# A change to a kernel

A Trainium2 kernel in raw Bass. Each change is traced through the code before it is run; then its result is given, and at the end why.

## The inputs

From the reference program:

~~~python
D_MODEL = 2048
BATCH = 1
SEQ = 256
DEPTH = 1
GRID_W = 64
CTX_LEN = 256
D_MIX = D_MODEL
D_ATTN = D_MIX // 2
D_RWKV = D_MIX - D_ATTN
HEAD_DIM = 64
N_HEADS_A = D_ATTN // HEAD_DIM
N_KV_HEADS = 4
GQA_GROUP = N_HEADS_A // N_KV_HEADS
WINDOW = 128
BLOCK = 128
BAND = BLOCK + 2 * WINDOW
ROPE_BASE = 10000.0
RWKV_HEAD = 64
N_HEADS_R = D_RWKV // RWKV_HEAD
D_DECAY_LORA = max(32, int(round(1.8 * D_RWKV ** 0.5 / 32)) * 32)
D_AAA_LORA = max(32, int(round(1.8 * D_RWKV ** 0.5 / 32)) * 32)
D_GATE_LORA = max(32, int(round(0.6 * D_RWKV ** 0.8 / 32)) * 32)
D_FF = -(-(8 * D_MODEL) // (3 * 256)) * 256
NORM_EPS = 1e-6
LNX_EPS = 64e-5
MASK_VALUE = -1e30
ATTN_SPLITS = (D_ATTN, N_KV_HEADS * HEAD_DIM, N_KV_HEADS * HEAD_DIM)
RWKV_SPLITS = (D_RWKV, D_RWKV, D_RWKV, D_DECAY_LORA, D_DECAY_LORA, D_AAA_LORA, D_AAA_LORA, D_GATE_LORA)
D_IN_ATTN = sum(ATTN_SPLITS)
D_IN_RWKV = sum(RWKV_SPLITS)
D_IN = D_IN_ATTN + D_IN_RWKV
F32 = jnp.float32
DEPTH_2 = 2
def setup_inputs(seed=0):
    out = dict(first_inputs(seed))
    for name, value in second_inputs(seed + 1).items():
        if name != "x":
            out[name + "_2"] = value
    return out
def setup_inputs(seed=0):
    import zlib
    import numpy as np
    out = dict(_drawn_inputs(seed))
    spreads = {}
    factors = {'attn_sink': 8.0,
     'k_a': 4.019,
     'lnx_g': 7.203,
     'lnx_b': 8.0,
     'norm_b_2': 8.0,
     'mem_norm_g_2': 8.0,
     'kv_norm_g_2': 8.0,
     'final_norm_g_2': 2.727}
    for name, (base, spread) in spreads.items():
        noise = np.random.default_rng([zlib.crc32(name.encode()), seed]).standard_normal(out[name].shape)
        drawn = base * np.exp(spread * noise) if base else spread * noise
        out[name] = jnp.asarray(drawn.astype(out[name].dtype))
    for name, factor in factors.items():
        out[name] = (out[name] * factor).astype(out[name].dtype)
    return out
~~~

## The kernel

This version passes the check below. Parts that the changes do not touch are left out, as marked.

~~~python
import itertools
from collections import Counter
from contextlib import ExitStack
import numpy as np
import concourse.bass as bass
from concourse import mybir
F32 = mybir.dt.float32
F32R = mybir.dt.float32r
ALU = mybir.AluOpType
ACT = mybir.ActivationFunctionType
AX = mybir.AxisListType
MUL, ADD, SUB, MAX = ALU.mult, ALU.add, ALU.subtract, ALU.max
# ... lines 13 to 18 left out
SEMAPHORES = (
# ... lines 20 to 31 left out
    + ["pre_mm", "pre_s", "pre_v", "pre_g", "inv_mm", "inv_v", "adv_mm", "adv_s", "adv_v"]
# ... lines 33 to 47 left out
def weight_stream():
# ... lines 49 to 51 left out
    for i, w in enumerate((f"mem{lay}", n, kg) for lay in range(2) for n in range(8) for kg in range(4)):
# ... lines 53 to 55 left out
    for kg, before in enumerate(BESIDE_NORM):
# ... lines 57 to 68 left out
    for k0, k1 in ((0, 4), (4, 8), (8, 11)):
        if k0 == 0:
            in_turns("ffn1", 0, "ffn3", 0)
        for j in range(max(1, 2 * k0), 2 * k1):
            for i, w in enumerate((name, j, kg) for name in ("ffn1", "ffn3") for kg in range(4)):
# ... lines 74 to 95 left out
    for j, (name, nt, kg) in enumerate(names):
# ... lines 97 to 103 left out
EARLY_LOADS = {GATE + i: (2 + i, free) for i, free in enumerate((
    ("pre_mm", (7, "L")), ("pre_v", (7, "bh")), ("inv_mm", (7, 5, 1, "T1")), ("inv_mm", (7, 5, 1, "T1"))))}
# ... lines 106 to 157 left out
class Program:
    own_sem = None
    end_sem = None
    def __init__(self, mem, io, out, sems, table, e=None):
        self.A, self.io, self.out, self.sems, self.table = mem.__getitem__, io, out, sems, table
# ... lines 163 to 165 left out
        self.ps = self.A("ps")
        self.names()
    def sig(self, name, key, by=1):
        self.count[name] += by
        if self.live:
            assert self.table[name, key] == self.count[name], (name, key)
        else:
            assert (name, key) not in self.table, (name, key)
            self.table[name, key] = self.count[name]
        return self.sems[name]
    def wait_ge(self, name, key):
        if not self.live:
            return
        v = self.table[name, key]
        if v > self.seen.get(name, 0):
            self.seen[name] = v
            self.e.wait_ge(self.sems[name], v)
# ... lines 183 to 196 left out
    def bank(self, b, name, key):
        pass
    def X(self, b):
        return self.ps[:, 4 + b, :]
    def G(self, b):
        return self.ps[:, b, :]
    def pair(self, b):
        return self.ps[:, b:b + 2, :].rearrange("p b n -> p (b n)")
# ... lines 205 to 207 left out
    def names(self):
        A = self.A
# ... lines 210 to 213 left out
        self.xt, self.mix, self.mod, self.sc, self.sc16 = A("x"), A("mix"), A("mod"), A("sc"), A("sc16")
# ... lines 215 to 242 left out
        self.rwc = A("rwc")
        self.joint = {n: A(n).rearrange("p (x c n) -> p x c n", x=2, c=8) for n in
                      ("lw", "t", "u", "Pinv", "T1", "R", "U", "Z")}
        self.PP = A("PP").rearrange("p (x c n) -> p x c n", x=2, c=8)
        self.sets = []
        for p in range(2):
            q = {n: A(n + str(p)).rearrange("p (x c n) -> p x c n", x=2, c=8) for n in
                 ("ar", "AKA", "btok", "ktok", "vtok", "Xt", "X", "BT")}
            for n, v in (("arr", A("kk")), ("AKAr", self.kT), ("BTr", self.vT)):
                q[n] = v[:, :, 128 * p:128 * p + 128].rearrange("p c (x n) -> p x c n", x=2)
            self.sets.append(q)
        self.backward_v = fc(self.wdad[:, 0, :])
# ... lines 255 to 268 left out
    def schedule(self):
# ... lines 270 to 281 left out
        both = [(fb, 0, "B", 128 * fb, "both", 0) for fb in range(2)]
# ... lines 283 to 314 left out
        for n, g in enumerate(outs):
# ... lines 316 to 319 left out
        for part, (k0, k1) in enumerate(((0, 4), (4, 8), (8, 11))):
# ... lines 321 to 355 left out
        before = None
# ... lines 357 to 412 left out
        at = T * (R % 2) if R >= 10 else 0
# ... lines 414 to 424 left out
    def gemm(self, name, nt, kgs, outs, frees, ev, w=256, kbase=0):
# ... lines 426 to 430 left out
        for b, at in enumerate(job.banks):
            self.bank(at, "ev_" + frees[0], (job.key, b if frees[1:] else 0))
        begun = set()
        kgs = list(kgs)
        for at, kg in enumerate(kgs):
# ... lines 436 to 448 left out
    def low(self, job):
        return self.ps[:, job.banks[0]:job.banks[0] + 2, T:2 * T]
    def high(self, job):
        return self.ps[:, job.banks[0]:job.banks[0] + 2, 0:T]
# ... lines 453 to 480 left out
    ev_shift2 = ev_kA = ev_vA = ev_q = rotate_q = ev_r = ev_gd = ev_mem = ev_x = glu_gate = swiglu = nothing
    reload_x = reload_x2 = begin_retention = begin_dilated = end = nothing
    normed = attn = no_steps
    def norm_in_place(self, which, r):
        yield from range(16)
    def take(self):
        self.pairs_taken += 1
        return 2 * (self.pairs_taken % 2)
    pairs_taken = 0
    def chunks(self, n):
        return n, 3 - n if n < 4 else 11 - n
    def tokens(self, n, first=0):
        f, b = (64 * (ck - first) for ck in self.chunks(n))
        return slice(f, f + 64), slice(b + 63, b - 1 if b else None, -1)
    def prepare(self, n):
        self.pre_lw(n, self.take())
        yield
        self.pre_ab(n, self.take())
        yield
        self.pre_decay(n, self.take())
        yield
        self.pre_kd(n)
        yield
        self.pre_kh(n)
        yield
        self.pre_v(n, self.take())
        yield
        self.pre_k(n, self.take())
        yield
        self.pre_b(n, self.take())
        yield
        self.pre_bt(n, self.take())
# ... lines 513 to 519 stand in the diff
        if n >= 4:
            self.pre_btr(n, self.take())
            yield
            self.pre_akr(n, self.take())
            yield
    def last_pre(self, n):
        return (n, "akr" if n >= 4 else "ak")
    def last_adv(self, n):
        return (n, "Z" if n < 7 else "Y")
    def advance(self, n):
        k = self.take()
        self.adv_av(n, k)
        yield
        self.adv_r(n, k)
        yield
        self.adv_u(n, self.take())
        yield
        if n >= 4:
            k = self.take()
            self.adv_yz(n, k)
            yield
            self.adv_y(n, k)
            yield
        if n < 7:
            self.adv_z(n, self.take())
            yield
    def woven(self, n):
        adv, pre = self.advance(n), self.preps[n + 2]
        next(adv)
        yield
        next(adv)
        yield
        if next(pre, "end") != "end":
            yield
        for _ in range(2):
            if next(pre, "end") != "end":
                yield
            if next(adv, "end") != "end":
                yield
        for _ in adv:
            yield
            if next(pre, "end") != "end":
                yield
# ... lines 563 to 576 stand in the diff
        for c in range(8):
            self.bonus_a(c, self.take())
            yield
            self.bonus_k(c)
            yield
            self.bonus_v(c, self.take())
            yield
    def even(self, v, lv):
# ... lines 585 to 590 stand in the diff
        self.fr = self.fence()
        self.preps = [self.prepare(n) for n in range(8)] + [self.bonus(), iter(())]
        rest(self.preps[0])
        run_all((self.preps[1], 1), (self.invert(0), 1))
        for n in range(8):
            run_all((self.woven(n), 1), (self.invert(n + 1) if n < 7 else iter(()), 1))
    def rwkv_out(self, outs):
        self.f1 = self.fence()
        assert self.f1 == RWKV_DONE
        self.out_begin()
        self.gate = len(TILES)
        self.split_mix(("att", 0), "HA", 0, 4, 0)
        self.split_ahead(self.i - AHEAD)
        self.split_mix(("att", 4), "HA", 4, 4, 4)
        self.split_ahead()
        finished = chain(alternate(*[self.out_mean(p) for p in range(4)]), *[self.out_rest(c) for c in range(8)])
        run_all((finished, 2), (chain(*[limited(g, 2) for g in outs[:4]]), 1))
    bonus_begin = bonus_a = bonus_k = bonus_v = nothing
    def key_norms(self):
        yield from range(10)
    def key_scales(self):
        yield from range(8)
    def out_mean(self, p):
        yield from range(3)
    rwkv_lora = rwkv_load = rwkv_begin = out_begin = split_mix = nothing
    out_rest = no_steps
    pre_lw = pre_ab = pre_decay = pre_v = pre_kd = pre_kh = pre_k = pre_b = pre_bt = pre_x = pre_xt = pre_ak = pre_btr = pre_akr = nothing
    adv_av = adv_r = adv_u = adv_z = adv_yz = adv_y = inv_t1 = inv_x = inv_xt = nothing
    def tile(self, name, nt, kind, acts, finish):
        m = self.m2
        self.m2 += 1
        return m, self.then_rotate(self.gemm(name, nt, range(4), self.halved(kind, acts), "v2" if finish[:3] == "rot" else "v",
                                             lambda j: self.finish(finish, j, m)))
    def then_rotate(self, g):
        for i, _ in enumerate(g):
# ... lines 626 to 657 left out
        for tiles, after in groups:
# ... lines 659 to 668 left out
        before = None
        for tiles, after in groups:
# ... lines 671 to 748 left out
def fc(ap):
    return ap.rearrange("p (c n) -> p c n", c=8)
def fc16(ap):
    return ap.rearrange("p (c n) -> p c n", c=16)
def bc(ap, n, m):
    return ap.unsqueeze(1).to_broadcast([128, n, m])
def bcol(ap, n, m):
    return ap.unsqueeze(2).to_broadcast([128, n, m])
SL = [slice(64 * c, 64 * c + 64) for c in range(8)]
HALF = (slice(0, 64), slice(64, 128))
class Tensor(Program):
# ... lines 760 to 763 left out
    def bank(self, b, name, key):
        if b in self.leaves:
            self.wait_ge(*self.leaves[b])
        self.leaves[b] = (name, key)
    def squares(self, r):
        yield
        self.bank(6, "root_s", r)
# ... lines 771 to 783 left out
    def ada_tile(self, t):
# ... lines 785 to 787 left out
        if t.kg == 0:
            self.bank(b, "mod_v", nt)
        self.wait_ge("silu_v", "sc16")
        self.wait_ge(f"raw{t.j % NRAW}", t.j)
        for g in range(4):
            k = 4 * t.kg + g
            m = self.e.matmul(self.G(b)[32 * g:32 * g + 32, 0:256], self.sc16[:, 32 * k:32 * k + 32], raw[:, g, :],
                              start=(t.kg == 0), stop=(t.kg == 3), skip_group_check=True)
        m.then_inc(self.sig("ada_mm", t.a), 1)
    def ada_sum(self, nt):
        self.wait_ge("part_s", nt)
        part = self.part(nt)
        for fb in range(2):
            m = self.e.matmul(self.G(self.ada_bank(nt))[:, 256 + 2 * fb:258 + 2 * fb], part[:, 128 * fb:128 * fb + 128], self.cst("sel", 2),
                              start=True, stop=True, skip_group_check=True)
        m.then_inc(self.sig("ada_end", nt), 1)
    def products(self, t, job, outs, w, kg, begun, final):
# ... lines 805 to 807 left out
        for kc in range(4):
            for n, (bi, off, kind, c0, acts, tb) in enumerate(outs):
# ... lines 810 to 819 left out
                if kc == 0 and not begun and job.key in PACED:
                    self.e.matmul(self.G(job.banks[bi])[:, 0:256], self.ident, self.cst("ident", 256), start=True, stop=True, skip_group_check=True)
# ... lines 822 to 840 left out
                for m, (o, x, y) in enumerate(pairs):
                    p = self.e.matmul(o, x, y, start=bi not in begun, stop=final and kc == 3 and m == len(pairs) - 1, skip_group_check=True)
                    begun.add(bi)
        p.then_inc(self.sig("mm", t.n), 1)
    def rope_product(self, R, raw, rot):
        b = self.rope_bank(R)
        if R < 10:
            self.bank(b, "rope_v", (R, "sin"))
        elif R % 2 == 0:
            self.bank(b, "rope_v", (R + 1, "sin"))
# ... lines 851 to 860 left out
    def attn(self):
        def scores(j):
            c, qb = divmod(j, 2)
            for half, r in enumerate(HALF):
                self.bank(4 + half, "at_v", (j, "mask"))
# ... lines 866 to 868 left out
            for half, r in enumerate(HALF):
                m = self.e.matmul(self.X(half), self.qT[r, c, 128 * qb:128 * qb + 128], self.kA[r, c // 4, :], start=True, stop=True)
            m.then_inc(self.sig("at_mm", (j, "s")), 1)
        def transposes(j, half):
            p = self.pbuf[j % 2][:, half, :]
            self.bank(6, "at_s", (j, half, "pt"))
# ... lines 875 to 878 left out
        def products(j):
            c, qb = divmod(j, 2)
            if qb == 0:
                self.bank(7, "at_s", (c, "out"))
# ... lines 883 to 885 left out
            for k in range(4):
                for half, r in enumerate(HALF):
# ... lines 888 to 905 left out
    def key_norms(self):
        squares = self.A("sq2")
        self.bank(2, "kk_v", "max")
# ... lines 909 to 917 left out
    def key_scales(self):
        squares = self.A("sq")
        for c in range(8):
            self.bank(c % 2, "kk_v", ("kk", c))
# ... lines 922 to 926 left out
    def bonus_a(self, c, k):
        aup = self.A("aup")
        self.bank(k, "out_s", (c, "th"))
        self.bank(k + 1, "out_s", (c, "th"))
        for d, h in enumerate(HALF):
            m = self.e.matmul(self.ps[:, k + d, 0:256], aup[h, 128 * c:128 * c + 128], self.wdad[h, 1, 256:512],
                              start=True, stop=True, skip_group_check=True)
        m.then_inc(self.sig("out_mm", (c, "a")), 1)
    def bonus_v(self, c, k):
        gup, gup2 = self.A("gup"), self.A("gup2")
        self.bank(k, "out_s", (c, "gate"))
        self.bank(k + 1, "out_v", (c, "bonus"))
        o = self.ps[:, k, 0:256]
        self.wait_ge("ld_gup", 1)
        self.wait_ge("ev_v", (("w_gd", 0, 0), ("g", 1)))
        self.e.matmul(o, gup[:, 128 * c:128 * c + 128], self.gd[:, 0, :], start=True, stop=False)
        self.e.matmul(o, gup2[96:128, 128 * c:128 * c + 128], self.gd[96:128, 1, :], start=False, stop=True).then_inc(self.sig("out_mm", (c, "gate")), 1)
        self.wait_ge("out_v", (c, "rk3"))
        self.e.matmul(self.ps[:, k + 1, 0:256], self.blk, self.rk[:, c % 4, :], start=True, stop=True).then_inc(self.sig("out_mm", (c, "rk")), 1)
    def two_banks(self, k, name, key):
        self.bank(k, name, key)
        self.bank(k + 1, name, key)
        return self.ps[:, k:k + 2, :].rearrange("p x (c n) -> p x c n", c=8)
    def pre_lw(self, n, k):
        wup, wd = self.A("wup"), self.A("lora")[:, 0, 64 * n:64 * n + 64]
        self.wait_ge("kk_s", "lora")
        self.wait_ge("ld_rwkv", 3)
        self.two_banks(k, "pre_v", (n, "lw1"))
        for j in range(2):
            for h in HALF:
                m = self.e.matmul(self.ps[h, k + j, :], wd[h, :], wup[h, 512 * j:512 * j + 512], start=True, stop=True)
        m.then_inc(self.sig("pre_mm", (n, "lw")), 1)
    def pre_ab(self, n, k):
# ... lines 960 to 975 stand in the diff
            for s, r in enumerate(HALF):
                for d, h in enumerate(HALF):
                    m = self.e.matmul(o[h, s, c, :], lhs(r, s, d, c), rhs(r, s, d, c), start=True, stop=True)
        m.then_inc(self.sig(name, key), 1)
    def unit(self, r, s, d, c):
        return self.ident[r, r]
    def pre_v(self, n, k):
        v = self.vT[:, :, 64 * n:64 * n + 64], self.backward_v
        for c in range(4):
            self.wait_ge("ev_v", (("w_v", c, 0), 1))
        self.wait_ge("pre_s", (n, "vb"))
        o = self.two_banks(k, "pre_s", (n, "vt"))
        self.by_feature(o, lambda r, s, d, c: v[d][r, c, :], self.unit, "pre_mm", (n, "v"))
    def pre_k(self, n, k):
        kh = self.joint["t"]
        o = self.two_banks(k, "pre_s", (n, "kt"))
        self.wait_ge("pre_v", (n, "kh"))
        self.by_feature(o, lambda r, s, d, c: kh[r, d, c, :], self.unit, "pre_mm", (n, "k"))
    def pre_b(self, n, k):
        bh = self.joint["u"]
        o = self.two_banks(k, "pre_s", (n, "btok"))
        self.wait_ge("pre_v", (n, "bh"))
        self.by_feature(o, lambda r, s, d, c: bh[r, d, c, :], self.unit, "pre_mm", (n, "b"))
    def pre_bt(self, n, k):
        bh, ar = self.joint["u"], self.sets[n % 2]["ar"]
        o = self.two_banks(k, "pre_v", (n, "BT"))
        self.wait_ge("pre_v", (n, "ar1"))
        self.by_feature(o, lambda r, s, d, c: bh[r, d, c, :], lambda r, s, d, c: ar[r, d, c, :], "pre_mm", (n, "bt"))
    def pre_x(self, n, k):
# ... lines 1005 to 1010 stand in the diff
        self.by_feature(o, lambda r, s, d, c: kh[r, d, c, :], lambda r, s, d, c: ar[r, d, c, :], "pre_mm", (n, "ak"))
    def pre_btr(self, n, k):
        bh, arr = self.joint["u"], self.sets[n % 2]["arr"]
        o = self.two_banks(k, "pre_v", (n, "BTr"))
        self.wait_ge("pre_v", (n, "arr1"))
        self.by_feature(o, lambda r, s, d, c: bh[r, d, c, :], lambda r, s, d, c: arr[r, d, c, :], "pre_mm", (n, "btr"))
    def pre_akr(self, n, k):
# ... lines 1018 to 1058 stand in the diff
        self.wait_ge("pre_v", (n, "AKA"))
# ... lines 1060 to 1067 stand in the diff
        if n:
            self.wait_ge("adv_mm", (n, "AV"))
# ... lines 1070 to 1088 stand in the diff
            for d, h in enumerate(HALF):
                for s, r in enumerate(HALF):
                    m = self.e.matmul(o[r, d, c, :], lhs[h, s, c, :], rhs[h, s, c, :], start=first and c == 0, stop=last, skip_group_check=True)
        return m
    def adv_z(self, n, k):
        q = self.sets[n % 2]
        o = self.two_banks(k, "adv_v", (n, "z1" if n else "z"))
        self.wait_ge("pre_s", (n, "kt"))
        self.by_token(o, q["ktok"], q["vtok"], True, False)
        self.wait_ge("pre_s", (n, "btok"))
        self.wait_ge("adv_s", (n, "U"))
        self.by_token(o, q["btok"], self.joint["U"], False, True).then_inc(self.sig("adv_mm", (n, "Z")), 1)
    def adv_yz(self, n, k):
        q, Z = self.sets[n % 2], self.joint["Z"]
        self.y_out = o = self.two_banks(k, "adv_s" if n < 6 else "adv_v", (n, "y"))
        self.wait_ge("pre_v", (n, "arr1"))
        for c in range(8):
            for d in range(2):
                for r in HALF:
                    m = self.e.matmul(o[r, d, c, :], Z[r, d, c, :], q["arr"][r, d, c, :], start=c == 0, stop=False, skip_group_check=True)
        m.then_inc(self.sig("adv_mm", (n, "YZ")), 1)
    def adv_y(self, n, k):
        q, o = self.sets[n % 2], self.y_out
        self.wait_ge("adv_mm", (n, "YZ"))
        self.wait_ge("pre_v", (n, "AKAr"))
        self.by_token(o, q["vtok"], q["AKAr"], False, False)
        self.wait_ge("adv_s", (n, "U"))
        self.by_token(o, self.joint["U"], q["BTr"], False, True).then_inc(self.sig("adv_mm", (n, "Y")), 1)
    def out_mean(self, p):
        y = self.yT[:, 2 * p:2 * p + 2, :].rearrange("p c n -> p (c n)")
        self.wait_fence(self.f1)
        self.bank(4 + p, "out_s", (p, "rt"))
        self.e.matmul(self.X(p), self.blk, y, start=True, stop=True).then_inc(self.sig("out_mm", (p, "m")), 1)
# ... lines 1122 to 1132 left out
    def add_squares(self):
        (r, n), self.sums = self.sums, None
        if n == 0:
            self.bank(4, "root_s", r + (r == 4))
        self.wait_ge("sq_s", (r, n))
        sq = self.work4[4 + n % 3]
        for c in range(2):
            m = self.e.matmul(self.X(0)[:, 0:T], self.ones, sq[:, c, :], start=(n == 0 and c == 0), stop=(n == 7 and c == 1), skip_group_check=True)
        if r == 4:
            self.wait_ge("sq_s", (5, n))
            for c in range(2):
                m = self.e.matmul(self.X(0)[:, T:2 * T], self.ones, sq[:, 2 + c, :], start=False, stop=(n == 7 and c == 1), skip_group_check=True)
# ... lines 1145 to 1161 left out
    def mem_head(self, h, mk, mv, mq, mg, ch):
# ... lines 1163 to 1165 left out
        self.bank(4, "mh_s", (h, "p"))
# ... lines 1167 to 1174 left out
        self.bank(5, "mh_s", (h, "pt"))
# ... lines 1176 to 1182 left out
        self.bank(6, "mh_v", (h, "mix"))
# ... lines 1184 to 1191 left out
    def ret_head(self, h, mq, mk, mv, mg, c, last):
# ... lines 1193 to 1195 left out
        self.bank(4, "rh_v", (h, "s"))
# ... lines 1197 to 1202 left out
        self.bank(5, "rh_v", (h, "o"))
# ... lines 1204 to 1211 left out
        self.bank(6, "rh_s", (h, "rt"))
# ... lines 1213 to 1217 left out
    def dil_head(self, ms, c, h, last):
        at = lambda m: self.ring[m % len(self.ring)]
        qs, ks, vs = ([at(m) for m in ms[3 * i:3 * i + 3]] for i in range(3))
        ob = h % 2
        self.bank(4 + ob, "dh_v", (h, "mix"))
        for m in ms[0:6]:
            self.wait_tile(m)
        for qb in range(2):
# ... lines 1226 to 1229 left out
            for x in banks:
                self.bank(x, "dh_v", (u, "m"))
# ... lines 1232 to 1235 left out
            for x in banks:
                self.bank(x, "dh_s", (u, "pt"))
# ... lines 1238 to 1252 left out
class Scalar(Program):
# ... lines 1254 to 1259 left out
    def squares(self, r):
        src = (self.m32, self.mix[:, 0:16, :], self.xt)[r]
# ... lines 1262 to 1272 left out
    def root(self, r):
        bank, group = (self.X(2), 3) if r < 3 else (self.X(0), 7)
# ... lines 1275 to 1277 left out
        self.rooted(self.rst[r % 2], bank[:, 0:T], 1.0 / 2048, 0).then_inc(self.sig("root_s", r), 1)
# ... lines 1279 to 1326 left out
    def rope_raw(self, R, bank, off, w, scale, key):
        if R >= 4:
            self.wait_ge("rope_v", (R - 4, "add"))
        self.act(self.tm[R % 4], self.G(bank)[:, off:off + w], ACT.Copy, scale=scale).then_inc(self.sig("ev_s", key), 1)
# ... lines 1331 to 1362 left out
    def attn(self):
        def context(j):
# ... lines 1365 to 1369 left out
            self.act(self.pbuf[j % 2][:, :, 256:512], self.ps[:, 4:6, 256:512], ACT.Copy).then_inc(self.sig("at_s", (j, "c")), 1)
# ... lines 1371 to 1407 left out
    def rwkv_load(self):
        self.wait_ge("mod_v", LATE - 1)
        self.e.dma_start(self.A("aup"), self.io["a_up"]).then_inc(self.sig("ld_rwkv", 0, 16), 16)
        self.wait_ge("at_mm", (15, "o"))
        self.wait_ge("at_v", (15, "mask"))
        self.wait_ge("rope_v", (9, "add"))
        for i, (dst, name) in enumerate((("rwc", "rwkv_c"), ("wup", "w_up"), ("w0r", "w0"))):
            self.e.dma_start(self.A(dst), self.io[name]).then_inc(self.sig("ld_rwkv", i + 1, 16), 16)
    def rwkv_lora(self):
        self.wait_ge("ev_v", (("w_wa", 0, 0), 1))
        self.wait_ge("mod_v", LATE - 1)
        f, b = (self.wdad[h].rearrange("p l (o n) -> p l o n", o=2) for h in HALF)
        to_f, to_b = (self.A("lora")[h].rearrange("p l (o n) -> p l o n", o=2) for h in HALF)
# ... lines 1421 to 1426 left out
    def key_norms(self):
# ... lines 1428 to 1434 left out
        inverse = self.A("inv")
# ... lines 1436 to 1439 left out
    def key_scales(self):
        inverse = self.A("inv")
        self.wait_ge("mm", self.used["HA"])
        for c in range(8):
            self.wait_ge("kk_v", "rc")
            self.act(self.A("sq")[:, c, :].rearrange("p (b h n) -> p b h n", b=4, h=2),
                     inverse[:, :, c, :].unsqueeze(3).to_broadcast([128, 4, 2, 64]), ACT.Copy).then_inc(self.sig("kk_s", ("wide", c)), 1)
            yield
    def bonus_begin(self):
        self.wait_ge("pre_mm", (7, "lw"))
# ... lines 1450 to 1452 left out
        self.wait_ge("pre_mm", (7, "ab"))
        self.wait_ge("pre_v", (7, "arr1"))
        self.wait_ge("inv_mm", (6, 5, 1, "xt"))
    def bonus_a(self, c, k):
# ... lines 1457 to 1459 left out
        for d in range(2):
            at = 32 + 8 * d + c
            self.act(self.th[:, c % 2, d, :], self.ps[:, k + d, 0:256], ACT.Tanh, bias=self.cols[:, at:at + 1],
# ... lines 1463 to 1467 left out
    def bonus_v(self, c, k):
        self.wait_ge("out_mm", (c, "gate"))
        self.act(self.A(f"gate{c // 4}")[:, c % 4, :], self.ps[:, k, 0:256], ACT.Copy).then_inc(self.sig("out_s", (c, "gate")), 1)
# ... lines 1471 to 1475 left out
    def pre_lw(self, n, k):
        lw = self.A("lw")
        self.wait_ge("pre_v", (n, "lw1"))
        self.act(lw, lw, ACT.Tanh, scale=0.5).then_inc(self.sig("pre_s", (n, "lw0")), 1)
        self.wait_ge("pre_s", (n, "lw0"))
        self.act(lw, lw, ACT.Identity, scale=-0.5 * DECAY, bias=self.A("hk")[:, 16:17]).then_inc(self.sig("pre_s", (n, "lw")), 1)
    def pre_ab(self, n, k):
        t = self.A("t")
        if n:
            self.wait_ge("pre_mm", (n - 1, "v"))
# ... lines 1486 to 1488 left out
    def pre_decay(self, n, k):
        L = self.ps[:, k:k + 2, :].rearrange("p x (c n) -> p x c n", c=8)
        self.wait_ge("pre_mm", (n, "L"))
        if n:
            self.wait_ge("pre_v", (n - 1, "bh"))
        self.act(self.joint["Pinv"], L, ACT.Exp, scale=-1.0).then_inc(self.sig("pre_s", (n, "Pinv")), 1)
# ... lines 1495 to 1497 left out
    def pre_v(self, n, k):
        self.wait_ge("pre_mm", (n, "v"))
        self.wait_done(n)
        self.act(self.A(f"vtok{n % 2}"), self.pair(k), ACT.Copy).then_inc(self.sig("pre_s", (n, "vt")), 1)
    def pre_k(self, n, k):
        self.wait_ge("pre_mm", (n, "k"))
        self.act(self.A(f"ktok{n % 2}"), self.pair(k), ACT.Copy).then_inc(self.sig("pre_s", (n, "kt")), 1)
    def pre_b(self, n, k):
        self.wait_ge("pre_mm", (n, "b"))
# ... lines 1507 to 1517 left out
    def adv_y(self, n, k):
        if n < 6:
            self.wait_ge("adv_mm", (n, "Y"))
            for d, tx in enumerate(self.tokens(n, 4)):
                self.act(self.yT[:, :, tx], fc(self.ps[:, k + d, :]), ACT.Copy).then_inc(self.sig("adv_s", (n, "y" if d else "y0")), 1)
# ... lines 1523 to 1555 left out
    def reload_x(self):
        self.wait_fence(self.f2)
        self.e.dma_start(self.xt, self.io["xT"]).then_inc(self.sig("ld_x2", 0, 16), 16)
        self.e.dma_start(self.silu_in, self.io["c_rows"]).then_inc(self.sig("ld_c2", 0, 16), 16)
    def ev_x(self, job, n, gate, r):
# ... lines 1561 to 1565 left out
        self.act(self.work4[4 + n % 3][:, 0:2, :], self.xt[:, 2 * n:2 * n + 2, :], ACT.Square).then_inc(self.sig("sq_s", (r, n)), 1)
        if r == 4:
            for c in range(2):
                at = 2 * n + c
                self.act(self.work4[4 + n % 3][:, 2 + c, :], self.xt[:, at, :], ACT.Square,
# ... lines 1571 to 1601 left out
        at = 8 * lay + n
# ... lines 1603 to 1656 left out
    def begin_dilated(self):
        self.wait_fence(self.f8)
        self.e.dma_start(self.io["x_keep"], self.xt).then_inc(self.sig("st_x", 0, 16), 16)
# ... lines 1660 to 1677 left out
    def reload_x2(self):
        self.wait_fence(self.f9)
        self.e.dma_start(self.xt, self.io["x_keep"]).then_inc(self.sig("ld_x3", 0, 16), 16)
class Vector(Program):
    own_sem, end_sem = "own_v", "end_v"
    def tt(self, out, a, b, op):
        return self.e.tensor_tensor(out, a, b, op)
# ... lines 1685 to 1691 left out
    def begin(self):
# ... lines 1693 to 1697 left out
        self.e.tensor_copy(self.sc16.rearrange("p (k n) -> p k n", n=16),
                           self.sc.unsqueeze(2).to_broadcast([128, 32, 16])).then_inc(self.sig("silu_v", "sc16"), 1)
# ... lines 1700 to 1707 left out
    def normed(self, k, r, dst):
        gain = {0: self.cst("mem_g", 16), 1: self.gs[:, 16:32], 2: self.gs[:, 0:16], 3: self.gs[:, 0:16], 4: self.gs[:, 16:32],
                5: self.cst("norm_b", 16), 6: self.cst("kv_g", 16)}[k]
        src = {0: self.m32, 1: self.mix}.get(k, self.xt)
# ... lines 1712 to 1766 left out
    def ada_sum(self, nt):
        dst = self.mod[:, 4 * nt:4 * nt + 4].rearrange("p (f t) -> p f t", t=2)
        src = self.G(self.ada_bank(nt))[:, 256:260].rearrange("p (f t) -> p f t", t=2)
        b = self.cst("ada_b", 96)[:, 2 * nt:2 * nt + 2].unsqueeze(2).to_broadcast([128, 2, 2])
# ... lines 1771 to 1780 left out
        for t, at in ((0, 0), (1, 16)):
# ... lines 1782 to 1827 left out
    def attn(self):
        negative = self.gs[:, 16:32]
        def scores(j):
# ... lines 1831 to 1836 left out
            self.tt(p[:, :, 0:256], self.ps[:, 4:6, 0:256], bc(self.amask[:, qb, :], 2, 256), ADD).then_inc(self.sig("at_v", (j, "mask")), 1)
            self.wait_ge("at_v", (j, "mask"))
# ... lines 1839 to 1880 left out
    def key_norms(self):
        inverse = self.A("inv").rearrange("p b c h -> p (b c h)")
# ... lines 1883 to 1897 left out
    def bank16(self, k):
        return self.pair(k).rearrange("p (c n) -> p c n", c=16)
    def mask(self, at, n):
        return self.rwc[:, at:at + 64].unsqueeze(1).to_broadcast([128, n, 64])
# ... lines 1902 to 1904 left out
    def pre_lw(self, n, k):
# ... lines 1906 to 1909 left out
        self.wait_ge("pre_mm", (n, "lw"))
        if n:
            self.wait_ge("pre_mm", (n - 1, "L"))
        self.tt(self.A("lw"), self.pair(k), self.A("w0r"), ADD).then_inc(self.sig("pre_v", (n, "lw1")), 1)
    def pre_ab(self, n, k):
        self.wait_ge("pre_mm", (n, "ab"))
        if n:
            self.wait_ge("pre_mm", self.last_pre(n - 1))
        self.tt(self.x16(self.joint["t"]), self.bank16(k), bcol(self.cst("a0", 16), 16, 64), ADD).then_inc(self.sig("pre_v", (n, "ab1")), 1)
    def pre_decay(self, n, k):
        t, u, kk, tk = self.joint["t"], self.joint["u"], self.A("kk"), self.tokens(n)
# ... lines 1921 to 1923 left out
    def pre_kd(self, n):
        t, t16, tk = self.joint["t"], self.x16(self.joint["t"]), self.tokens(n)
        self.wait_ge("pre_v", (n, "u1"))
        self.stt(t16, t16, -1.0, bcol(self.A("hk")[:, 0:16], 16, 64), ADD, MUL).then_inc(self.sig("pre_v", (n, "tb")), 1)
        self.wait_ge("pre_v", (n, "tb"))
        for d in range(2):
            self.stt(t[:, d], t[:, d], 1.0, self.kT[:, :, tk[d]], ADD, MUL).then_inc(self.sig("pre_v", (n, f"kd{d}")), 1)
    def pre_kh(self, n):
        t, u, Pinv = self.A("t"), self.A("u"), self.A("Pinv")
        self.wait_ge("pre_v", (n, "kd1"))
        self.wait_ge("pre_s", (n, "Pinv"))
        self.tt(t, t, Pinv, MUL).then_inc(self.sig("pre_v", (n, "kh")), 1)
        self.stt(u, u, -0.5, Pinv, MUL, MUL).then_inc(self.sig("pre_v", (n, "bh")), 1)
    def pre_v(self, n, k):
        ar, kk, tk = self.sets[n % 2]["ar"], self.A("kk"), self.tokens(n)
        self.wait_ge("pre_s", (n, "PP"))
        self.wait_done(n)
        for d in range(2):
            self.tt(ar[:, d], self.PP[:, d, :, 0:64], kk[:, :, tk[d]], MUL).then_inc(self.sig("pre_v", (n, f"ar{d}")), 1)
        if n >= 2:
            self.wait_ge("adv_v", (n - 2, "z"))
        self.e.tensor_copy(self.pcs[n % 2], self.x16(self.PP)[:, :, 64]).then_inc(self.sig("pre_v", (n, "pc")), 1)
    def pre_k(self, n, k):
        if n >= 4:
            tx = self.tokens(n, 4)
            for c in range(4):
                self.wait_ge("ev_v", (("w_r", c, 0), 0))
            for d in range(2):
                self.tt(self.sets[n % 2]["arr"][:, d], self.PP[:, d, :, 1:65], self.rT[:, :, tx[d]], MUL).then_inc(self.sig("pre_v", (n, f"arr{d}")), 1)
    def pre_bt(self, n, k):
        self.wait_ge("pre_mm", (n, "bt"))
        self.tt(fc16(self.A(f"BT{n % 2}")), self.bank16(k), self.mask(448, 16), MUL).then_inc(self.sig("pre_v", (n, "BT")), 1)
    def pre_x(self, n, k):
        X = fc16(self.A(f"X{n % 2}"))
        self.wait_ge("pre_mm", (n, "x"))
# ... lines 1959 to 1967 stand in the diff
        self.wait_ge("pre_mm", (n, "ak"))
        self.tt(fc16(self.A(f"AKA{n % 2}")), self.bank16(k), self.mask(448, 16), MUL).then_inc(self.sig("pre_v", (n, "AKA")), 1)
    def pre_btr(self, n, k):
        self.wait_ge("pre_mm", (n, "btr"))
        for s in range(2):
            self.tt(self.sets[n % 2]["BTr"][:, s], fc(self.ps[:, k + s, :]), self.mask(512, 8), MUL).then_inc(
                self.sig("pre_v", (n, "BTr" if s else "BTr0")), 1)
    def pre_akr(self, n, k):
        self.wait_ge("pre_mm", (n, "akr"))
# ... lines 1977 to 1995 stand in the diff
            self.wait_ge("adv_s", (5, "y"))
            for d, tx in enumerate(self.tokens(n, 4)):
                y = self.yT[:, :, tx]
                self.tt(y, y, fc(self.ps[:, k + d, :]), ADD).then_inc(self.sig("adv_v", (n, "y" if d else "y0")), 1)
    def adv_z(self, n, k):
        Z, z16, pc = self.A("Z"), fc16(self.A("Z")), bcol(self.pcs[n % 2], 16, 64)
        self.wait_ge("adv_mm", (n, "Z"))
        if n == 0:
            self.wait_ge("pre_v", (n, "pc"))
            self.tt(z16, self.bank16(k), pc, MUL).then_inc(self.sig("adv_v", (n, "z")), 1)
        else:
            self.tt(Z, Z, self.pair(k), ADD).then_inc(self.sig("adv_v", (n, "z1")), 1)
            self.wait_ge("adv_v", (n, "z1"))
            self.tt(z16, z16, pc, MUL).then_inc(self.sig("adv_v", (n, "z")), 1)
    def bonus_begin(self):
        self.wait_ge("inv_mm", (6, 5, 1, "T1"))
    def bonus_a(self, c, k):
        rk = self.rk[:, c % 4, :]
        self.wait_ge("out_s", (c, "th"))
        if c >= 4:
            self.wait_ge("out_mm", (c - 4, "rk"))
        self.tt(rk, self.th[:, c % 2, 0, :], self.th[:, c % 2, 1, :], ADD).then_inc(self.sig("out_v", (c, "rk0")), 1)
    def bonus_k(self, c):
        rk, rkc = self.rk[:, c % 4, :], self.cst("r_k", 8)[:, c:c + 1]
        self.wait_ge("out_s", (c, "rk1"))
        self.tt(rk, rk, self.kT[:, c, 256:512], MUL).then_inc(self.sig("out_v", (c, "rk2")), 1)
        self.wait_ge("out_v", (c, "rk2"))
        self.stt(rk, rk, rkc, self.rT[:, c, :], MUL, MUL).then_inc(self.sig("out_v", (c, "rk3")), 1)
    def bonus_v(self, c, k):
        self.wait_ge("out_mm", (c, "rk"))
        self.tt(self.rT[:, c, :], self.ps[:, k + 1, 0:256], self.vT[:, c, 256:512], MUL).then_inc(self.sig("out_v", (c, "bonus")), 1)
# ... lines 2027 to 2052 left out
    def ev_x(self, job, n, gate, r):
# ... lines 2054 to 2061 left out
        for fb, part, key in parts:
            c = 2 * n + fb
            self.wait_x(c)
            if gate is None:
                t = self.tt(self.xt[:, c, :], self.xt[:, c, :], part, ADD)
            else:
                t = self.stt(self.xt[:, c, :], part, self.mods[:, gate, 0, c:c + 1], self.xt[:, c, :], MUL, ADD)
# ... lines 2069 to 2101 left out
    def norm_in_place(self, which, r):
        gain = self.cst(("final1", "final2")[which], 16)
        self.wait_ge("rms_v", r)
        for c in range(16):
            self.wait_x(c)
            self.stt(self.xt[:, c, :], self.xt[:, c, :], gain[:, c:c + 1], self.rst[r % 2], MUL, MUL).then_inc(self.sig("fin_v", (which, c)), 1)
# ... lines 2108 to 2166 left out
    def ret_head(self, h, mq, mk, mv, mg, c, last):
# ... lines 2168 to 2181 left out
        self.tt(o, self.X(1).rearrange("p (c n) -> p c n", c=2), rr.unsqueeze(1).to_broadcast([128, 2, 256]), MUL).then_inc(
# ... lines 2183 to 2208 left out
    def tt(self, out, a, b, op):
        return self.e.tensor_tensor(out, a, b, op)
# ... lines 2211 to 2269 left out
class Sync(Program):
    def schedule(self):
        A, io = self.A, self.io
# ... lines 2273 to 2275 left out
        quarters = {start + 4 * q: (dst, src, name, q) for start, dst, src, name in
                    ((20, self.mix[:, 0:16, :], "ctxT", "ld_ctx"), (52, self.xt, "xT", "ld_x")) for q in range(4)}
# ... lines 2278 to 2300 left out
        for c in range(0, 16, 4):
            self.wait_ge("fin_v", (1, c + 3))
            self.e.dma_start(self.out[:, c:c + 4, :], self.xt[:, c:c + 4, :]).then_inc(self.sig("st_out", c, 16), 16)
# ... lines 2304 to 2316 left out
def memory(nc, base):
    m = {}
    def at(name, off, shape, dt=F32):
        m[name] = nc.alloc_sbuf_tensor_at(name, [128, *shape], dt, offset=base + off)[:]
# ... lines 2321 to 2329 left out
    for i, n in enumerate(("hbh", "hbl", "hah", "hal")):
# ... lines 2331 to 2341 left out
    at("rwc", c, [704])
# ... lines 2343 to 2356 left out
    for i, n in enumerate(("Xt1", "btok1", "lw", "Pinv", "X1", "BT1", "ktok1", "AKA1", "ar1", "vtok1", "T1", "R", "U", "Z")):
        at(n, 4 * i * K, [1024])
    for i, n in enumerate(("t", "u", "ar0", "X0")):
        at(n, hal + 4 * i * K, [1024])
    for i, n in enumerate(("vtok0", "btok0")):
        at(n, hbh + 8 * K + 4 * i * K, [1024])
    for i, n in enumerate(("BT0", "Xt0", "ktok0", "AKA0")):
        at(n, hbl + 4 * i * K, [1024])
    at("aup", mx + 16 * K, [1024])
# ... lines 2366 to 2372 left out
    at("inv", c - 6144, [4, 8, 2])
# ... lines 2374 to 2381 left out
def bass_program(nc, io, out):
    with ExitStack() as ctx:
# ... lines 2384 to 2386 left out
        mem["ps"] = ctx.enter_context(nc.psum_tensor("ps", [128, 8, 512], F32))[:]
# ... lines 2388 to 2396 left out
def tables():
# ... lines 2398 to 2421 left out
    inv = (f(1.0) / (f(10000.0) ** np.linspace(0.0, 1.0, 64, dtype=f))).astype(f)
    ang = (t.astype(f)[None, :] * inv[p % 64][:, None]).astype(f)
# ... lines 2424 to 2442 left out
def tiled(w, width=256):
    k, n = w.shape
    return np.ascontiguousarray(w.reshape(k // 512, 4, 128, n // width, width).transpose(3, 0, 2, 1, 4))
def kernel(**inputs):
# ... lines 2447 to 2483 left out
    for name, a in arrays.items():
        a = np.ascontiguousarray(a)
        feed[f"in_{name}"] = a
        io[name] = nc.dram_tensor(f"in_{name}", a.shape, mybir.dt.from_np(a.dtype), kind="ExternalInput").ap()
# ... lines 2488 to 2494 left out
~~~

## The check

Each version is built for the chip and then run in the instruction-level simulator with its race detector on. The run must end, and the outputs must be finite and agree with the reference within bounds. A version can fail by a data race, a semaphore race, a deadlock, NaN or inf, wrong values, a read of memory that it has not written, or a refusal by the build. The simulator fills memory that was never written with NaN and refuses most reads of bytes that still belong to an earlier tile.

## Change 1, to the kernel above

~~~diff
--- before.py
+++ after.py
@@ -513,7 +513,7 @@
         yield
         self.pre_x(n, self.take())
         yield
-        self.pre_xt(n)
+        self.pre_xt(n, self.take())
         yield
         self.pre_ak(n, self.take())
         yield
@@ -563,14 +563,20 @@
         yield from pre
     def invert(self, n):
         for lv in range(1, 6):
-            for s in range(2):
-                self.inv_t1(n, lv, s)
+            for g in range(2):
+                self.inv_t1(n, lv, g)
                 yield
-            for s in range(2):
+            for g in range(2):
                 if lv < 5:
-                    self.inv_x(n, lv, s)
-                self.inv_xt(n, lv, s)
+                    self.inv_x(n, lv, g)
+                self.inv_xt(n, lv, g)
                 yield
+    def inv_bank(self, g):
+        return self.ps[:, 4 + 2 * g:6 + 2 * g, 0:256].rearrange("p s (i n) -> p s i n", i=4)
+    def x_bank(self, g):
+        return self.ps[:, 4 + 2 * g:6 + 2 * g, 0:128]
+    def xt_bank(self, g):
+        return self.ps[:, 4 + 2 * g, 128:384].rearrange("p (s n) -> p s n", s=2)
     def bonus(self):
         self.bonus_begin()
         yield
@@ -585,6 +591,8 @@
         return v.rearrange("... (b t n) -> ... b t n", t=2, n=2 ** lv)[..., 0, :]
     def odd(self, v, lv):
         return v.rearrange("... (b t n) -> ... b t n", t=2, n=2 ** lv)[..., 1, :]
+    def stream(self, v, g):
+        return v[:, :, 4 * g:4 * g + 4, :]
     def rwkv(self):
         self.f0 = self.fence()
         self.rwkv_begin()
@@ -960,16 +968,18 @@
         aup, ad = self.A("aup"), self.A("lora")[:, 1, 64 * n:64 * n + 64]
         o = self.two_banks(k, "pre_v", (n, "ab1"))
         for c in range(8):
-            for d, h in enumerate(HALF):
-                m = self.e.matmul(o[:, d, c, :], aup[h, 128 * c:128 * c + 128], ad[h, :], start=True, stop=True)
+            for i, r in enumerate(HALF):
+                for d, h in enumerate(HALF):
+                    m = self.e.matmul(o[r, d, c, :], aup[h, 128 * c + 64 * i:128 * c + 64 * i + 64], ad[h, :], start=True, stop=True)
         m.then_inc(self.sig("pre_mm", (n, "ab")), 1)
     def pre_decay(self, n, k):
         lw, tri = self.A("lw"), self.rwc[:, 640:704]
         o = self.two_banks(k, "pre_s", (n, "PP"))
         self.wait_ge("pre_s", (n, "lw"))
         for c in range(8):
-            for d, h in enumerate(HALF):
-                m = self.e.matmul(o[:, d, c, :], lw[h, 128 * c:128 * c + 128], tri[h, :], start=True, stop=True)
+            for i, r in enumerate(HALF):
+                for d, h in enumerate(HALF):
+                    m = self.e.matmul(o[r, d, c, :], lw[h, 128 * c + 64 * i:128 * c + 64 * i + 64], tri[h, :], start=True, stop=True)
         m.then_inc(self.sig("pre_mm", (n, "L")), 1)
     def by_feature(self, o, lhs, rhs, name, key):
         for c in range(8):
@@ -1005,6 +1015,14 @@
         bh, ar = self.joint["u"], self.sets[n % 2]["ar"]
         o = self.two_banks(k, "pre_v", (n, "X1"))
         self.by_feature(o, lambda r, s, d, c: ar[r, d, c, :], lambda r, s, d, c: bh[r, d, c, :], "pre_mm", (n, "x"))
+    def pre_xt(self, n, k):
+        bh, ar = self.joint["u"], self.sets[n % 2]["ar"]
+        o = self.two_banks(k, "pre_v", (n, "Xt1"))
+        for c in range(8):
+            for s, r in enumerate(HALF):
+                for d in range(2):
+                    m = self.e.matmul(o[HALF[d ^ s], s, c, :], bh[r, d, c, :], ar[r, d, c, :], start=True, stop=True)
+        m.then_inc(self.sig("pre_mm", (n, "xt")), 1)
     def pre_ak(self, n, k):
         kh, ar = self.joint["t"], self.sets[n % 2]["ar"]
         o = self.two_banks(k, "pre_v", (n, "AKA"))
@@ -1018,41 +1036,47 @@
         kh, arr = self.joint["t"], self.sets[n % 2]["arr"]
         o = self.two_banks(k, "pre_v", (n, "AKAr"))
         self.by_feature(o, lambda r, s, d, c: kh[r, d, c, :], lambda r, s, d, c: arr[r, d, c, :], "pre_mm", (n, "akr"))
-    def inv_t1(self, n, lv, s):
+    def inv_t1(self, n, lv, g):
         q = self.sets[n % 2]
-        self.bank(4 + s, "inv_v", (n, lv, s, "T1"))
-        o = fc(self.X(s))
+        self.bank(("inv", g), "inv_v", (n, lv, g, "xt"))
+        o = self.inv_bank(g)
         if lv == 1:
             self.wait_ge("pre_v", (n, "BT"))
             self.wait_ge("pre_v", (n, "X"))
         else:
-            self.wait_ge("inv_v", (n, lv - 1, s, "x"))
-        for c in range(8):
-            for h in HALF:
-                m = self.e.matmul(o[h, c, :], q["BT"][h, s, c, :], q["X"][h, s, c, :], start=True, stop=True)
-        m.then_inc(self.sig("inv_mm", (n, lv, s, "T1")), 1)
-    def inv_x(self, n, lv, s):
+            self.wait_ge("inv_v", (n, lv - 1, g, "x"))
+        for i in range(4):
+            c = 4 * g + i
+            for s in range(2):
+                for d, h in enumerate(HALF):
+                    m = self.e.matmul(o[HALF[d ^ s], s, i, :], q["BT"][h, s, c, :], q["X"][h, s, c, :], start=True, stop=True)
+        m.then_inc(self.sig("inv_mm", (n, lv, g, "T1")), 1)
+    def inv_x(self, n, lv, g):
         q, T1 = self.sets[n % 2], self.joint["T1"]
-        self.bank(6 + s, "inv_v", (n, lv, s, "x"))
-        o = self.X(2 + s)[:, 0:256].rearrange("p (c n) -> p c n", c=8)
-        self.wait_ge("inv_v", (n, lv, s, "T1"))
+        o = self.x_bank(g).rearrange("p s (i n) -> p s i n", i=4)
+        self.wait_ge("inv_v", (n, lv, g, "T1"))
         if lv == 1:
             self.wait_ge("pre_v", (n, "Xt"))
         else:
-            self.wait_ge("inv_v", (n, lv - 1, s, "xt"))
-        for c in range(8):
-            for h in HALF:
-                m = self.e.matmul(o[h, c, :], q["Xt"][h, s, c, :], self.even(T1[h, s, c, :], lv), start=True, stop=True)
-        m.then_inc(self.sig("inv_mm", (n, lv, s, "x")), 1)
-    def inv_xt(self, n, lv, s):
+            self.wait_ge("inv_v", (n, lv - 1, g, "xt"))
+        for i in range(4):
+            c = 4 * g + i
+            for s in range(2):
+                for d, h in enumerate(HALF):
+                    at = HALF[d ^ s]
+                    self.e.matmul(o[h, s, i, :], q["Xt"][at, s, c, :], self.even(T1[at, s, c, :], lv), start=True, stop=True)
+    def inv_xt(self, n, lv, g):
         q, T1 = self.sets[n % 2], self.joint["T1"]
-        self.bank(4 + s, "inv_v", (n, lv, s, "xt"))
-        o = self.X(s)[:, 0:256].rearrange("p (c n) -> p c n", c=8)
-        self.wait_ge("inv_v", (n, lv, s, "T1"))
-        for c in range(8):
-            for h in HALF:
-                m = self.e.matmul(o[h, c, :], T1[h, s, c, :], self.odd(q["Xt"][h, s, c, :], lv), start=True, stop=True)
-        m.then_inc(self.sig("inv_mm", (n, lv, s, "xt")), 1)
+        o = self.xt_bank(g).rearrange("p s (i n) -> p s i n", i=4)
+        self.wait_ge("inv_v", (n, lv, g, "T1"))
+        if lv == 1:
+            self.wait_ge("pre_v", (n, "Xt"))
+        for i in range(4):
+            c = 4 * g + i
+            for s in range(2):
+                for h in HALF:
+                    m = self.e.matmul(o[h, s, i, :], T1[h, s, c, :], self.odd(q["Xt"][h, s, c, :], lv), start=True, stop=True)
+        m.then_inc(self.sig("inv_mm", (n, lv, g, "xt")), 1)
     def adv_av(self, n, k):
         q = self.sets[n % 2]
         self.r_out = o = self.two_banks(k, "adv_s", (n, "R"))
@@ -1060,8 +1084,8 @@
         self.wait_ge("pre_s", (n, "vt"))
         for c in range(8):
             for s in range(2):
-                for h in HALF:
-                    m = self.e.matmul(o[h, s, c, :], q["AKA"][h, s, c, :], q["vtok"][h, s, c, :], start=c == 0, stop=n == 0, skip_group_check=True)
+                for d, h in enumerate(HALF):
+                    m = self.e.matmul(o[HALF[d ^ s], s, c, :], q["AKA"][h, s, c, :], q["vtok"][h, s, c, :], start=c == 0, stop=n == 0, skip_group_check=True)
         m.then_inc(self.sig("adv_mm", (n, "AV" if n else "R")), 1)
     def adv_r(self, n, k):
         q, Z, o = self.sets[n % 2], self.joint["Z"], self.r_out
@@ -1070,19 +1094,20 @@
             self.wait_ge("adv_v", (n - 1, "z"))
             for c in range(8):
                 for s, r in enumerate(HALF):
-                    for d, h in enumerate(HALF):
-                        m = self.e.matmul(o[h, s, c, :], q["ar"][r, d, c, :], Z[r, d, c, :], start=False, stop=True, skip_group_check=True)
+                    for d in range(2):
+                        m = self.e.matmul(o[HALF[d ^ s], s, c, :], q["ar"][r, d, c, :], Z[r, d, c, :], start=False, stop=True, skip_group_check=True)
             m.then_inc(self.sig("adv_mm", (n, "R")), 1)
     def adv_u(self, n, k):
         q, R = self.sets[n % 2], self.joint["R"]
         o = self.two_banks(k, "adv_s", (n, "U"))
-        for s in range(2):
-            self.wait_ge("inv_v", (n, 5, s, "xt"))
+        for g in range(2):
+            self.wait_ge("inv_v", (n, 5, g, "xt"))
         self.wait_ge("adv_s", (n, "R"))
         for c in range(8):
             for s in range(2):
-                for h in HALF:
-                    m = self.e.matmul(o[h, s, c, :], q["Xt"][h, s, c, :], R[h, s, c, :], start=True, stop=True)
+                for d, h in enumerate(HALF):
+                    at = HALF[d ^ s]
+                    m = self.e.matmul(o[h, s, c, :], q["Xt"][at, s, c, :], R[at, s, c, :], start=True, stop=True)
         m.then_inc(self.sig("adv_mm", (n, "U")), 1)
     def by_token(self, o, lhs, rhs, first, last):
         for c in range(8):
@@ -1959,9 +1984,10 @@
         self.tt(X, self.bank16(k), self.mask(0, 16), MUL).then_inc(self.sig("pre_v", (n, "X1")), 1)
         self.wait_ge("pre_v", (n, "X1"))
         self.tt(X, X, self.mask(576, 16), ADD).then_inc(self.sig("pre_v", (n, "X")), 1)
-    def pre_xt(self, n):
-        BT, Xt = fc16(self.A(f"BT{n % 2}")), fc16(self.A(f"Xt{n % 2}"))
-        self.tt(Xt, BT, self.mask(384, 16), MUL).then_inc(self.sig("pre_v", (n, "Xt1")), 1)
+    def pre_xt(self, n, k):
+        Xt = fc16(self.A(f"Xt{n % 2}"))
+        self.wait_ge("pre_mm", (n, "xt"))
+        self.tt(Xt, self.bank16(k), self.mask(384, 16), MUL).then_inc(self.sig("pre_v", (n, "Xt1")), 1)
         self.wait_ge("pre_v", (n, "Xt1"))
         self.tt(Xt, Xt, self.mask(576, 16), ADD).then_inc(self.sig("pre_v", (n, "Xt")), 1)
     def pre_ak(self, n, k):
@@ -1977,19 +2003,24 @@
         for s in range(2):
             self.tt(self.sets[n % 2]["AKAr"][:, s], fc(self.ps[:, k + s, :]), self.mask(512, 8), MUL).then_inc(
                 self.sig("pre_v", (n, "AKAr" if s else "AKAr0")), 1)
-    def inv_t1(self, n, lv, s):
-        self.wait_ge("inv_mm", (n, lv, s, "T1"))
+    def inv_t1(self, n, lv, g):
+        self.wait_ge("inv_mm", (n, lv, g, "T1"))
         if lv > 1:
-            self.wait_ge("inv_mm", (n, lv - 1, s, "xt"))
-        self.tt(self.joint["T1"][:, s], fc(self.X(s)), self.mask(64 * lv, 8), MUL).then_inc(self.sig("inv_v", (n, lv, s, "T1")), 1)
-    def added(self, v, b):
-        return self.tt(v, v, b[:, 0:256].rearrange("p (c b n) -> p c b n", c=8, b=v.shape[2]), ADD)
-    def inv_x(self, n, lv, s):
-        self.wait_ge("inv_mm", (n, lv, s, "x"))
-        self.added(self.even(self.sets[n % 2]["X"][:, s], lv), self.X(2 + s)).then_inc(self.sig("inv_v", (n, lv, s, "x")), 1)
-    def inv_xt(self, n, lv, s):
-        self.wait_ge("inv_mm", (n, lv, s, "xt"))
-        self.added(self.odd(self.sets[n % 2]["Xt"][:, s], lv), self.X(s)).then_inc(self.sig("inv_v", (n, lv, s, "xt")), 1)
+            self.wait_ge("inv_mm", (n, lv - 1, g, "xt"))
+        mask = self.rwc[:, 64 * lv:64 * lv + 64].unsqueeze(1).unsqueeze(1).to_broadcast([128, 2, 4, 64])
+        self.tt(self.stream(self.joint["T1"], g), self.inv_bank(g), mask, MUL).then_inc(self.sig("inv_v", (n, lv, g, "T1")), 1)
+    def parts_of(self, v, g, lv):
+        return self.stream(v, g).rearrange("p s i (b t n) -> p s (i b) t n", t=2, n=2 ** lv)
+    def inv_x(self, n, lv, g):
+        self.wait_ge("inv_mm", (n, lv, g, "xt"))
+        v = self.parts_of(self.sets[n % 2]["X"], g, lv)[:, :, :, 0, :]
+        o = self.x_bank(g).rearrange("p s (b n) -> p s b n", n=2 ** lv)
+        self.tt(v, v, o, ADD).then_inc(self.sig("inv_v", (n, lv, g, "x")), 1)
+    def inv_xt(self, n, lv, g):
+        self.wait_ge("inv_mm", (n, lv, g, "xt"))
+        v = self.parts_of(self.sets[n % 2]["Xt"], g, lv)[:, :, :, 1, :]
+        o = self.xt_bank(g).rearrange("p s (b n) -> p s b n", n=2 ** lv)
+        self.tt(v, v, o, ADD).then_inc(self.sig("inv_v", (n, lv, g, "xt")), 1)
     def adv_y(self, n, k):
         if n >= 6:
             self.wait_ge("adv_mm", (n, "Y"))
~~~

### Trace

1. Hunks, in order.
- `prepare`: `pre_xt` takes a bank pair.
- `invert`: the index is now g (chunks 4g to 4g+3), not s. New views: `inv_bank` (banks 4+2g and 5+2g, columns 0:256), `x_bank` (the same banks, 0:128), `xt_bank` (bank 4+2g, 128:384).
- `stream`: slices chunks.
- `pre_ab`, `pre_decay`: M=128 products split into two M=64.
- Tensor `pre_xt`: new, increments `pre_mm` (n,"xt").
- `inv_t1`, `inv_x`, `inv_xt`: T1 goes to half d^s, key `("inv", g)`, and the "x" increment of `inv_mm` is gone.
- `adv_av`, `adv_r`, `adv_u`: R lies at half d^s.
- Vector `pre_xt`, `inv_*`: Xt comes from PSUM; adds go by g.

2. `take()`. Does the extra call break a pair held over two steps? Every engine but Sync runs the same generators, so the parities agree. `adv_av`/`adv_r` hold k over the two opening `next(adv)` calls, with no take between. `adv_yz` is the fourth adv step, the last in `for _ in range(2)`; `for _ in adv` then takes `adv_y` at once. The inversions take no pair. In prepare(0) the order lw 2, ab 0, decay 2, v 0, k 2, b 0, bt 2, x 0, xt 2, ak 0 makes xt wait for (0,"BT"), which Vector signals without needing xt. No cycle arises.

3. `pre_ab`: `o[r, d, c, :]` gets columns 128c+64i to +64 of `aup`. i=0 fills partitions 0:64 and i=1 fills 64:128, the same 128 features as before. Row tile h writes only bank k+d, so two row tiles never meet in a bank. `pre_decay` is the same with `lw`.

4. `pre_xt` operands. bh: `pre_b` waited for `pre_v` (n,"bh"). ar: `pre_bt` waited for "ar1". May u be overwritten while this product reads it? Vector's `pre_ab(n+1)` waits for `last_pre(n)`, "ak" or "akr", issued after xt; the Trainium skill's TensorE page says MATMULs start and complete in program order. The product is bh^T ar, the one `pre_bt` forms, at half d^s. Row tile s writes only bank k+s.

5. Values of Xt. Before: raw·mask448·mask384 plus mask576. Now: raw·mask384 plus mask576. X uses mask0 alone on its raw product, and level 0 of Xt is its transpose, so mask384 is naturally a complete mask. The table lines are left out. Direction 1 reads tokens reversed and one mask column serves both halves, so masks that depend on p mod 64 are consistent with swapping halves. That is an inference about an unseen table.

6. Layout algebra for s=1. BT and X stay at half d; T1 = BT^T X goes to half 1-d, where Xt also lies. `inv_x` reads Xt[at] and T1[at] and writes half h=d, matching X. `inv_xt` reads both at h and writes h, matching Xt. `adv_av` reads AKA and vtok at d and writes R at d^s; `adv_r` adds there. `adv_u` reads Xt[at], R[at] and writes U at d, as `by_token` expects in `adv_z` and `adv_y`. All are consistent.

7. Row tiles against bank and quadrant. The skill's PSUM page says two TensorE writes from different row tiles of one tiling mode into one bank × quadrant at the same time raise a collision. Bank 4+2g: T1 s=0 row d to half d; x s=0 likewise; xt, both s, row h to half h. Bank 5+2g: T1 s=1 row 0 to half 1, row 1 to half 0; x s=1 row at=1-d to half d, again row 0 to half 1. No quadrant sees two row tiles. `adv_r` writes bank k+s from row s into both halves, where `adv_av` used rows by d; does it overlap? `self.wait_ge("adv_mm", (n, "AV"))` stands before it. `adv_u` uses row at to half d: one row per quadrant.

8. Bank handover in the inversion. n=0, lv=1, g=0: T1 fills banks 4,5 columns 0:256; Vector reads and signals T1; `inv_x` and `inv_xt` wait for it before overwriting. They use 0:128 of banks 4,5 and 128:384 of bank 4: disjoint. Vector's `inv_x` waits for "xt", signalled after both products, so PE is not writing that pair while Vector reads. lv=2: `bank(("inv", 0), ...)` waits for `inv_v` (0,1,0,"xt"), after "x" on Vector. n=1, lv=1 waits for (0,5,0,"xt"). g=1 uses banks 6,7 alone.

9. lv=5 has no `inv_x`, so its wait for (n,4,g,"xt") is missing; does `inv_xt` read a stale Xt? The bank wait of `inv_t1(n,5,g)` is exactly for (n,4,g,"xt"). T1's overwrite waits for `inv_mm` (n,lv-1,g,"xt"); across n, Vector's `inv_xt(n-1,5,g)` already waited for level 5.

10. Same-engine reads after writes on Vector. X written at lv-1 is awaited by PE before T1, and Vector then awaits T1. Xt runs through the bank wait likewise; at lv=1 PE waits for `pre_v` X and Xt.

11. Old keys 4 to 7 are no longer taken by the inversion. Can it enter while attention's readers use those banks? `rwkv_load` waits for `at_mm` (15,"o") and `at_v` (15,"mask") before `ld_rwkv` 3, which `pre_lw` awaits on PE. Scalar's last context and output copies precede its `pre_s` increments; its queue is strict FIFO by the skill, and PE waits for `pre_s`. On leaving, `adv_u(7)` waits for (7,5,g,"xt") for both g, so later users on PE follow all inversion reads.

12. Start flags. In `adv_av`, c=0 starts once per bank s and half d^s; later c find clear bits and overwrite. The bits set then make `adv_r` accumulate. Other new products are single ones with start=True, which clears bits and not data, so the neighbouring x and xt results survive.

13. Shapes. `parts_of` at lv=1 gives [128,2,64,2] after picking t; `x_bank` splits 128 into 64×2. At lv=5 both are [128,2,4,32]. (i b) merges: b has 64/2^(lv+1) steps of 2^(lv+1), totalling 64. The mask is [128,2,4,64] with steps 0,0,1: three free dims, one PSUM input per instruction. Legal.

14. Removed signals. No printed line waits for `inv_mm` "x". `EARLY_LOADS` uses (7,5,1,"T1"), still the last reader of BT1 and X1; Vector no longer reads BT1. The `bonus_begin` keys with index 1 exist and still come last of their kind. `wait_done` and `fence` are left out.

15. Weighing. No fault was found. The riskiest new access is `inv_x`/`inv_xt` sharing bank 4+2g with T1; it is closed by the T1 wait and by the `("inv", g)` wait on "xt". What remains open is the unseen mask table and helpers. The forecast is that the check passes.

Verdict before the run: it passes the check (chance of passing: 87 in 100).

### Result

The version passed the check. It also gave the right result on a Trainium2 chip.

## Why change 1 passed

A near version failed with a data race:

~~~text
PsumBankConflict: PSUM bank conflict (core 0): PE WRITE(ps) and the earlier DVE READ(ps) both use PSUM bank 4, partitions 0-31, and nothing orders them: the earlier instruction is DVE instruction #597 and engine PE is only synchronized with DVE instructions through #595.
Prior Instruction I-34789 : DVE TensorTensor wait:S[inv_mm]>=1 out=[dt.float32@T1_85_set:[[1024, 128], [512, 2], [1, 256]]] in=[dt.float32@ps_set+2048:[[4096, 128], [512, 2], [1, 256]], dt.float32@rwc_63_set+64:[[704, 128], [0, 2], [0, 4], [1, 64]]] op=AluOpType.mult  update:S[inv_v]++1
[cut]
~~~

From that version to this one:

~~~diff
--- before.py
+++ after.py
@@ -573,9 +573,9 @@
                 yield
     def inv_bank(self, g):
-        return self.ps[:, 4:6, 256 * g:256 * g + 256].rearrange("p s (i n) -> p s i n", i=4)
+        return self.ps[:, 4 + 2 * g:6 + 2 * g, 0:256].rearrange("p s (i n) -> p s i n", i=4)
     def x_bank(self, g):
-        return self.ps[:, 6:8, 256 * g:256 * g + 128]
+        return self.ps[:, 4 + 2 * g:6 + 2 * g, 0:128]
     def xt_bank(self, g):
-        return self.ps[:, 4, 256 * g:256 * g + 256].rearrange("p (s n) -> p s n", s=2)
+        return self.ps[:, 4 + 2 * g, 128:384].rearrange("p (s n) -> p s n", s=2)
     def bonus(self):
         self.bonus_begin()
@@ -1039,5 +1039,5 @@
     def inv_t1(self, n, lv, g):
         q = self.sets[n % 2]
-        self.bank(("T1", g), "inv_v", (n, lv, g, "T1"))
+        self.bank(("inv", g), "inv_v", (n, lv, g, "xt"))
         o = self.inv_bank(g)
         if lv == 1:
@@ -1054,5 +1054,4 @@
     def inv_x(self, n, lv, g):
         q, T1 = self.sets[n % 2], self.joint["T1"]
-        self.bank(("x", g), "inv_v", (n, lv, g, "x"))
         o = self.x_bank(g).rearrange("p s (i n) -> p s i n", i=4)
         self.wait_ge("inv_v", (n, lv, g, "T1"))
@@ -1066,9 +1065,7 @@
                 for d, h in enumerate(HALF):
                     at = HALF[d ^ s]
-                    m = self.e.matmul(o[h, s, i, :], q["Xt"][at, s, c, :], self.even(T1[at, s, c, :], lv), start=True, stop=True)
-        m.then_inc(self.sig("inv_mm", (n, lv, g, "x")), 1)
+                    self.e.matmul(o[h, s, i, :], q["Xt"][at, s, c, :], self.even(T1[at, s, c, :], lv), start=True, stop=True)
     def inv_xt(self, n, lv, g):
         q, T1 = self.sets[n % 2], self.joint["T1"]
-        self.bank(("T1", g), "inv_v", (n, lv, g, "xt"))
         o = self.xt_bank(g).rearrange("p s (i n) -> p s i n", i=4)
         self.wait_ge("inv_v", (n, lv, g, "T1"))
@@ -2016,5 +2013,5 @@
         return self.stream(v, g).rearrange("p s i (b t n) -> p s (i b) t n", t=2, n=2 ** lv)
     def inv_x(self, n, lv, g):
-        self.wait_ge("inv_mm", (n, lv, g, "x"))
+        self.wait_ge("inv_mm", (n, lv, g, "xt"))
         v = self.parts_of(self.sets[n % 2]["X"], g, lv)[:, :, :, 0, :]
         o = self.x_bank(g).rearrange("p s (b n) -> p s b n", n=2 ** lv)
~~~

The riskiest spot is PSUM in the inversion, where Tensor starts group g=1 while Vector may still be reading group g=0. `return self.ps[:, 4 + 2 * g:6 + 2 * g, 0:256]...` gives g=0 banks 4 and 5 and g=1 banks 6 and 7, so the two groups share no bank.

The near version used `self.ps[:, 4:6, 256 * g:256 * g + 256]`: different columns, same banks. Its message names a Vector read at `ps_set+2048`, which is bank 4, column 0, with the level-1 mask at `rwc_63_set+64`. That is the T1 read of g=0 at n=0, lv=1. The PE write is not identified; it is likely `inv_t1(0, 1, 1)`. Under the key `("T1", g)` its bank wait finds no earlier entry for g=1, and otherwise it waits only for `pre_v` keys, so nothing orders it after that read.

The deciding rule is in the message and in the Trainium skill's PSUM page: two engines may not touch one bank and quadrant at once, even at disjoint columns.

Within a group, reuse is closed by `self.wait_ge("inv_v", (n, lv, g, "T1"))` before the x and xt products, and by `self.bank(("inv", g), "inv_v", (n, lv, g, "xt"))` before the next T1. The near version on a chip: not run.

The trace in hindsight. The forecast was right. Step 8 decided it: it gives each group its own bank pair and orders every handover inside a pair. Step 7 adds that no bank quadrant gets products from two unordered row tiles, and step 9 finds the wait that covers level 5.



Step 5 rested on a guess about the mask table, whose lines are left out; the passing values in the simulator and on the chip settle it for these inputs. Step 11 rested partly on left-out attention and Scalar lines, and step 14 leaves `wait_done` and `fence` open. The simulator run reported no race there.

To carry over. When work on PSUM is regrouped so that one group's matmuls overlap another group's Vector reads, check that the groups use different banks, not just different columns, and follow the bank wait of each group's first use, where no earlier entry exists.
